# A change to a kernel

A Trainium2 kernel in raw Bass. Each change is traced through the code before it is run; then its result is given, and at the end why.

## The inputs

From the reference program:

~~~python
D_MODEL = 1024
BATCH = 1
SEQ = 1024
DEPTH = 1
CHUNK = 64
EPS = 1e-6
SSM_HEADS = 16
SSM_HEAD_DIM = 64
SSM_D_INNER = SSM_HEADS * SSM_HEAD_DIM
SSM_GROUPS = 2
SSM_STATE = 128
SSM_CONV = 4
SSM_XBC = SSM_D_INNER + 2 * SSM_GROUPS * SSM_STATE
GDN_HEADS = 8
GDN_DK = 128
GDN_DV = 128
GDN_KEY = GDN_HEADS * GDN_DK
GDN_VAL = GDN_HEADS * GDN_DV
GDN_CONV = 4
GDN_QKV = 2 * GDN_KEY + GDN_VAL
D_FF = 4 * D_MODEL
FFN_CONV = 3
PLE_DIM = 256
IN_SIZES = (SSM_D_INNER, SSM_XBC, SSM_HEADS, GDN_QKV, GDN_VAL, GDN_HEADS, GDN_HEADS, 2 * D_MODEL)
IN_SPLITS = tuple(sum(IN_SIZES[:j + 1]) for j in range(len(IN_SIZES) - 1))
D_IN = sum(IN_SIZES)
kernel_name = 'hybrid_ssd_deltanet_parallel_gated_block'
~~~

The reference program's inputs, by name, type and shape:

~~~text
x: float32 [1, 1024, 1024]
p: float32 [1, 1, 1024, 256]
g_mix_pre: float32 [1, 1024]
w_in: float32 [1, 1024, 8736]
conv_ssm_w: float32 [1, 4, 1536]
conv_ssm_b: float32 [1, 1536]
ssm_dt_bias: float32 [1, 16]
ssm_a_log: float32 [1, 16]
ssm_d: float32 [1, 16]
ssm_norm_g: float32 [1, 1024]
conv_gdn_w: float32 [1, 4, 3072]
gdn_dt_bias: float32 [1, 8]
gdn_a_log: float32 [1, 8]
gdn_norm_g: float32 [1, 128]
w_br_ssm: float32 [1, 1024, 1024]
w_br_gdn: float32 [1, 1024, 1024]
w_out: float32 [1, 1024, 1024]
g_mix_post: float32 [1, 1024]
g_ffn_pre: float32 [1, 1024]
w_ffn_gate: float32 [1, 1024, 4096]
w_ffn_up: float32 [1, 1024, 4096]
conv_ffn_w: float32 [1, 3, 4096]
conv_ffn_b: float32 [1, 4096]
w_ffn_down: float32 [1, 4096, 1024]
g_ffn_post: float32 [1, 1024]
w_ple_gate: float32 [1, 1024, 1024]
w_ple_proj: float32 [1, 256, 1024]
g_ple_post: float32 [1, 1024]
~~~

## The kernel

This version passes the check below. Parts that the changes do not touch are left out, as marked.

~~~python
import numpy as np
import concourse.bass as bass
from concourse import mybir
from concourse.alu_op_type import AluOpType as ALU
from contextlib import ExitStack
D_MODEL, SEQ = 1024, 1024
P = 128
KD = D_MODEL // P
NCH = SEQ // P
SSM_HEADS, SSM_HEAD_DIM, SSM_GROUPS = 16, 64, 2
HPG = SSM_HEADS // SSM_GROUPS
GDN_HEADS, GDN_DK = 8, 128
# ... lines 13 to 29 left out
def hybrid_block_kernel(nc, x, p, g_mix_pre, w_in, conv_ssm_w, conv_ssm_b, ssm_dt_bias, ssm_a_log, ssm_d, ssm_norm_g,
# ... lines 31 to 51 left out
    def sem(name):
        return ctx.enter_context(nc.semaphore(name))
    ident = sb("ident", [P, P])
    ones = sb("ones", [P, P])
# ... lines 56 to 75 left out
    ps = ctx.enter_context(nc.psum_tensor("ps", [P, 8, 512], f32))
    def buf(b):
        return ps[:, 2 * b:2 * b + 2, :].rearrange("p a n -> p (a n)")
# ... lines 79 to 145 left out
    sqs = sb("sqs", [P, KD, P], f32, ph2)
# ... lines 147 to 152 left out
    bs = sb("bs", [P, 2 * SSM_GROUPS, P], f32, ph2)
# ... lines 154 to 167 left out
    yrs = sqs[:, 0:SSM_GROUPS, :]
# ... lines 169 to 192 left out
    spill_c = spill.rearrange("j q t -> q j t")
    def weights_k(w):
        return w.rearrange("l (k q) n -> q (l k) n", q=P)
    consts_done = sem("consts_done")
    params_in = sem("params_in")
    hv_in = sem("hv_in")
    hv_done = sem("hv_done")
    x_in = [sem(f"x_in{i}") for i in range(4)]
    grow_in, d_in = sem("grow_in"), sem("d_in")
    x_sq, x_mean, x_fac, h_row = sem("x_sq"), sem("x_mean"), sem("x_fac"), sem("h_row")
    p_in = sem("p_in")
    xt_kept = sem("xt_kept")
    small_in = sem("small_in")
    raw_in = [sem(f"raw_in{i}") for i in range(2)]
    unit_begun = sem("unit_begun")
    pool_met, dve_met = sem("pool_met"), sem("dve_met")
    split_done = sem("split_done")
    tile_done = [sem(f"tile_done{i}") for i in range(NBUF)]
    tile_free = [sem(f"tile_free{i}") for i in range(NBUF)]
    pads_done = sem("pads_done")
    norm_rs = sem("norm_rs")
    norm_h = sem("norm_h")
    hi_done = sem("hi_done")
    lo_done = sem("lo_done")
    head_act = sem("head_act")
    head_dve = sem("head_dve")
    tm_dve = sem("tm_dve")
    tm_act = sem("tm_act")
    cum_kept = sem("cum_kept")
    conv_step = sem("conv_step")
    conv_out = sem("conv_out")
    spilled = [sem(f"spilled{i}") for i in range(2)]
    a_in = sem("a_in")
    a_dn, a_dq = ([sem(f"{n}{i}") for i in range(2)] for n in ("a_dn", "a_dq"))
    a_sq, a_sum, a_rs, a_qk, a_vt, a_bv, a_gram, a_seg, a_exp, a_gd, a_kt, a_kd = (
        sem(n) for n in ("a_sq", "a_sum", "a_rs", "a_qk", "a_vt", "a_bv", "a_gram", "a_seg", "a_exp", "a_gd", "a_kt", "a_kd"))
    kept_qk, kept_bk = sem("kept_qk"), sem("kept_bk")
    kept_d, kept_n = ([sem(f"{n}{i}") for i in range(2)] for n in ("kept_d", "kept_n"))
    blocks_in, sub_step, d_kept, tm_kept = sem("blocks_in"), sem("sub_step"), sem("d_kept"), sem("tm_kept")
    in_xbc, in_qk, in_bv, in_kd, in_mq, in_dec, in_z, in_g, in_nt, in_d = (
        sem(n) for n in ("in_xbc", "in_qk", "in_bv", "in_kd", "in_mq", "in_dec", "in_z", "in_g", "in_nt", "in_d"))
    ys_kept, yg_kept = sem("ys_kept"), sem("yg_kept")
    zeroed, seg_done, xd_ready, xcd_ready, s_ssm_dec, s_gdn_dec = (
        sem(n) for n in ("zeroed", "seg_done", "xd_ready", "xcd_ready", "s_ssm_dec", "s_gdn_dec"))
    r_done, h_done, xt_done, sc_done, ks_done, qs_done, off_done, vn_done, ds_done, o_done, diag_done, st_done, yt_done, \
        yssq_done, ot_done = (
            sem(n) for n in ("r_done", "h_done", "xt_done", "sc_done", "ks_done", "qs_done", "off_done", "vn_done", "ds_done",
# ... lines 240 to 245 stand in the diff
    y_c = y_cm.rearrange("j q t -> q j t")
    nb_c = nb_dram.rearrange("(c h b) (j i) -> c h b j i", h=GDN_HEADS, b=4, j=32)
    d_c = d_dram.rearrange("(c h b) (i j) -> c h b i j", h=2 * GDN_HEADS, b=4, i=32)
    d_rows = d_dram.rearrange("(m c k r) e -> m c k r e", m=2, c=4, k=2)
    N_CONST, N_PARAM_DMA = 15, 12
    def branch_weights(which, n):
        return weights_k((w_br_ssm, w_br_gdn)[which])[:, :, n * 256:(n + 1) * 256]
    y_in, mg_in, res_in, res4_in, out_kept = (
        [sem(f"{n}{i}") for i in range(2)] for n in ("y_in", "mg_in", "res_in", "res4_in", "out_kept"))
    p4_in, x1_kept = sem("p4_in"), sem("x1_kept")
    gated, mixed, acc_done, x1_step, x2_step, e_done, fin_step = (
        sem(n) for n in ("gated", "mixed", "acc_done", "x1_step", "x2_step", "e_done", "fin_step"))
    late_sum, late_ln = sem("late_sum"), sem("late_ln")
    sq_done, gelu_done, f_hi_done, p_hi_done, fconv, f_lo_done, p_lo_done = (
        sem(n) for n in ("sq_done", "gelu_done", "f_hi_done", "p_hi_done", "fconv", "f_lo_done", "p_lo_done"))
    block = ctx.enter_context(nc.Block())
    U_SMALL, U_PROJ = 0, 1
    O_XT = [0, 1, 2, 3, 18, 19, 22, 23]
    O_H = [4, 5, 6, 7, 10, 11, 14, 15]
    O_SMALL, O_XBC0 = 8, 9
    O_P, O_PAR = [26, 27], 30
    O_XBC = 33
    H_SLOTS = [(0, 0), (0, 1), (1, 0), (1, 1)]
    UNUSED = {0: 6, 1: 6, 3: 1}
    O_QKV = O_XBC + XBC_T
    O_TM = O_QKV + 16
    O_QKV1 = O_TM + 2
    O_CUM = O_QKV1 + 4
    O_QKV2 = O_CUM + 3
    O_A = O_QKV2 + 4
    MG_PLAIN = 3
    MG_MIX = MG_T - MG_PLAIN
    O_MG = O_A + 32
    O_MIX = O_MG + MG_PLAIN
    O_BRS = O_MIX + NBUF * MG_MIX
    U_BRS = 1 + N_SPILL
    U_A, U_MG, U_MIX = 1 + J_Z, 1 + J_MG, 1 + J_MG + MG_PLAIN
    def xbc_use(o0, n):
        return O_XBC0 if (o0, n) == (O_XBC, 0) else o0 + n
    PROJ = [("ssm", COL_XBC, 4, J_XS, O_XBC), ("ssm", COL_XBC + 4 * P, XBC_T - 4, J_XS + 4, O_XBC + 4),
            ("gdn", COL_QKV, 16, J_Q, O_QKV), ("gdn", COL_QKV + 16 * P, 4, J_V, O_QKV1),
            ("gdn", COL_QKV + 20 * P, 4, J_V + 4, O_QKV2)]
    A_BUF = O_A % NBUF
    assert A_BUF == 2
    def a_use(m):
        return A_BUF + m % 2, O_A // NBUF + m // 2
    def used_ahead(o, b):
# ... lines 293 to 310 left out
    def wait_buffer(eng, o0, n=0, it=None, per=0):
        b, c = uses(o0, n, it, per)
        if it is not None or c > 0:
            eng.wait_ge(tile_free[b], c)
        return b
# ... lines 316 to 329 left out
    def split_unit(pool, u0, n, it=None, per=0, k=KD):
# ... lines 331 to 349 left out
        nc.gpsimd.tensor_scalar(hi, raw, 1.0, 0.0, ALU.mult, ALU.add).then_inc(split_done, 1)
        pool.wait_ge(split_done, 2 * u + 1 if it is None else it * (2 * per) + (2 * u + 1))
        nc.gpsimd.tensor_tensor(lo, raw, hi.bitcast(f32), ALU.subtract).then_inc(split_done, 1)
    def pe_steps(pe, u, b, ks, mov, lo_from=None, begin=True):
        slot = u % 2
        for k in ks:
# ... lines 356 to 358 left out
            for half in range(2):
                o = ps[:, 2 * b + half, :]
                c = slice(half * 512, half * 512 + 512)
                first = nc.tensor.matmul(o, wh, mov[0][:, k, c], start=(k == 0), stop=False)
                if k == 0 and half == 0:
                    first.then_inc(unit_begun, 1)
                nc.tensor.matmul(o, wh, mov[1][:, k, c], start=False, stop=False)
                last = nc.tensor.matmul(o, wl, mov[0][:, k, c], start=False, stop=(k == KD - 1))
        if ks[-1] == KD - 1:
            last.then_inc(tile_done[b], 1)
    def pe_unit(pe, u0, o0, n, it=None, per=0, mov=None, ready=None, per_o=None):
# ... lines 370 to 372 left out
        pe_steps(pe, u, b, range(KD), mov, ready[1] if ready else None)
        return b
    def token_mean_by_dve(dve, stats, c, squares, n):
        ss, ms, inv, rs = stats
        dve.wait_ge(x_sq, squares)
        nc.vector.tensor_scalar(ms[:, c], ss[:, c], 1.0 / D_MODEL, EPS, ALU.mult, ALU.add).then_inc(x_mean, 1)
        dve.wait_ge(x_mean, n + 1)
        nc.vector.reciprocal(inv[:, c], ms[:, c]).then_inc(x_mean, 1)
    def token_refine_by_dve(dve, stats, c, factors, n):
# ... lines 382 to 387 left out
        nc.vector.tensor_scalar(inv[:, c], inv[:, c], -0.5, 1.5, ALU.mult, ALU.add).then_inc(x_mean, 1)
# ... lines 389 to 395 left out
    def head_softplus(dve):
# ... lines 397 to 403 left out
        then(v.tensor_scalar(r[2], r[1], 2.0, None, ALU.add))
# ... lines 405 to 408 left out
        for odd in (13, 11, 9, 7, 5, 3):
            then(v.scalar_tensor_tensor(out=r[1], in0=r[1], scalar=1.0 / odd, in1=r[3], op0=ALU.add, op1=ALU.mult))
        then(v.scalar_tensor_tensor(out=r[1], in0=r[1], scalar=1.0, in1=r[2], op0=ALU.add, op1=ALU.mult))
        then(v.tensor_scalar(r[0], r[0], 0.0, None, ALU.max))
        then(v.scalar_tensor_tensor(out=r[1], in0=r[1], scalar=2.0, in1=r[0], op0=ALU.mult, op1=ALU.add))
        assert step[0] == HEAD_SP
        dve.wait_ge(hv_done, 2)
        then(v.tensor_scalar(r[2], r[1], hv[:, 3:4], None, ALU.mult))
        assert step[0] == HEAD_L
    def by_chunk(ap):
        return ap.rearrange("p (c r) -> p c r", c=NCH)
    def tm_sources(dve):
        v = nc.vector
        dve.wait_ge(xt_kept, 48)
        b = wait_tile(dve, O_TM, 0)
        v.tensor_copy(tmh[:, :, TM_DT, :], by_chunk(buf(b))).then_inc(tile_free[b], 1)
        b = wait_tile(dve, O_TM, 1)
        v.tensor_copy(hrow[:, 0, :], buf(b)).then_inc(tile_free[b], 1)
        v.memset(hrow[:, 3, :], 0.0).then_inc(tm_dve, 1)
        dve.wait_ge(tile_free[b], uses(O_TM, 1)[1] + 1)
        dve.wait_ge(tm_dve, 1)
        v.tensor_copy(by_chunk(hrow[:, 3, :])[:, :, ROW_U:ROW_U + GDN_HEADS],
                      by_chunk(hrow[:, 0, :])[:, :, ROW_B:ROW_B + GDN_HEADS]).then_inc(tm_dve, 1)
    def tm_sums(dve):
        v = nc.vector
        b = wait_tile(dve, O_CUM, 0)
        v.tensor_copy(tmh[:, :, TM_CUM, :], by_chunk(buf(b))).then_inc(tile_free[b], 1)
        b = wait_tile(dve, O_CUM, 1)
        v.tensor_copy(hrow[:, 1, :], buf(b)).then_inc(tile_free[b], 1)
        b = wait_tile(dve, O_CUM, 2)
        v.tensor_copy(hrow[:, 2, :], buf(b)).then_inc(tile_free[b], 1)
        for i in (0, 2):
            b, c = uses(O_CUM, i)
            dve.wait_ge(tile_free[b], c + 1)
        v.tensor_tensor(tmh[:, :, TM_WD, :], by_chunk(hrow[:, 2, :]), tmh[:, :, TM_CUM, :], ALU.subtract).then_inc(tm_dve, 1)
    HA = GDN_HEADS // 2
    def bank(i, n=1):
        return ps[:, i:i + n, :].rearrange("p a n -> p (a n)")
    def heads_of(batch):
        return slice(batch * HA, batch * HA + HA)
    def wide(ap, n):
        return ap.unsqueeze(2).broadcast_to([P, ap.shape[1], n])
    GIVEN = {
        "sp": (a_in, a_dn[0], a_dn[1], a_dq[0], a_dq[1], in_xbc, in_qk, in_bv, in_kd, in_mq, in_dec, in_z, in_g, in_nt, in_d),
        "pool": (a_seg, seg_done, xd_ready, xcd_ready, s_ssm_dec, s_gdn_dec),
        "pe": (a_sum, a_gram, a_vt, a_kt, r_done, h_done, xt_done, sc_done, ks_done, qs_done, off_done, vn_done, ds_done, o_done,
               diag_done, st_done, yt_done, yssq_done, ot_done),
# ... lines 456 to 462 stand in the diff
            eng.sem_inc(s, 1)
    def after(eng, s, count):
        eng.wait_ge(s, count + 1)
    def tokens(c):
        return slice(c * P, c * P + P)
    def head_cols(c, at, n):
        return tmc[:, c, at:at + n]
    def flat(ap):
        return ap.rearrange("p h t -> p (h t)")
    def ready_to_mix(eng):
        a_ended(eng)
        for s in (kept_qk, kept_bk):
            after(eng, s, 16 * NCH)
        for i in range(2):
            after(eng, kept_d[i], 16 * NCH // 2)
            after(eng, kept_n[i], 64 * NCH // 2)
    def inverse_kept(eng):
        eng.wait_ge(d_kept, 2 * 16 * 8)
    def sp_mixer(sp):
        def block_load(m):
            if m < MG_T // 2:
                load_block(sp, w_in_k[:, :, COL_MG + 2 * P * m:COL_MG + 2 * P * m + 2 * P], (U_MG + 1) // 2, m)
            else:
                load_block(sp, branch_weights(0, m - MG_T // 2), (U_MG + 1) // 2, m)
        def load_qk(c):
            after(sp, ks_done, c * 2)
            after(sp, qs_done, c * 2)
            sp.dma_start(flat(qk[:, :, :]), gdn_in[c, 0]).then_inc(in_qk, 16)
        def load_bv(c):
            after(sp, r_step, c * 4)
            sp.dma_start(flat(bv[:, :, :]), gdn_in[c, 2, :, 0:1024]).then_inc(in_bv, 16)
        def load_xbc(c):
            after(sp, off_done, c)
            after(sp, xd_ready, c)
            after(sp, sc_done, c)
            sp.dma_start(xbc[:, :, :], spill_c[:, 0:XBC_T, tokens(c)]).then_inc(in_xbc, 16)
        def load_kd(c):
            after(sp, ds_done, c * 2)
            sp.dma_start(flat(kdec[:, :, :]), gdn_in[c, 2, :, 1024:2048]).then_inc(in_kd, 16)
        def load_mq(c):
            after(sp, o_done, c * 2)
            sp.dma_start(flat(mq[:, :, :]), gdn_in[c, 1, :, 0:1024]).then_inc(in_mq, 16)
        def load_dec(c):
            after(sp, diag_done, c * 2)
            sp.dma_start(dec[:, :, :], cum_rows[ROW_DT:ROW_DT + SSM_HEADS, tokens(c)].unsqueeze(0).broadcast_to([P, SSM_HEADS, P])
                         ).then_inc(in_dec, 16)
        def load_z(c):
            after(sp, y_mid, c * 2)
# ... lines 511 to 559 left out
    def pool_mixer(pool):
# ... lines 561 to 563 left out
        def decays(c):
# ... lines 565 to 568 left out
            g.tensor_tensor(dec[:, :, :], dec[:, :, :], m_incl[:, :].unsqueeze(1).broadcast_to([P, SSM_HEADS, P]), ALU.add
# ... lines 570 to 616 left out
    def pe_mixer(pe):
        t = nc.tensor
        PA, PB, PC = 2, 4, 6
        mov = (act_hi, act_lo)
        at = [0]
        def gemm(steps):
            for _ in range(steps):
# ... lines 624 to 627 left out
                pe_steps(pe, U_MIX + w, 0, range(k, k + 1), mov)
                at[0] += 1
        def by_head(pair, batch, lhs, rhs_of, done):
            for h in range(HA):
                hh = batch * HA + h
                last = t.matmul(bank(pair + batch)[:, h * P:(h + 1) * P], lhs(hh), rhs_of(hh), start=True, stop=True)
# ... lines 634 to 645 left out
        def x_rows_of(c):
            after(pe, in_xbc, c * 16 + 16)
            for k in range(KD):
                last = t.transpose(bank(PC, 2)[:, k * P:(k + 1) * P], xbc[:, k, :], ident[:, :])
            last.then_inc(xt_done, 1)
        def scores(c):
            for g in range(SSM_GROUPS):
                t.transpose(bank(PA)[:, g * P:(g + 1) * P], xbc[:, KD + g, :], ident[:, :])
            for g in range(SSM_GROUPS):
                last = t.matmul(bank(PA)[:, (2 + g) * P:(3 + g) * P], xbc[:, KD + g, :], xbc[:, KD + 2 + g, :], start=True, stop=True)
            last.then_inc(sc_done, 1)
        def diag(c, g):
            for i in range(HPG):
                h = g * HPG + i
                last = t.matmul(bank(PB, 2)[:, i * P:(i + 1) * P], dec[:, h, :],
# ... lines 661 to 664 left out
        def main(c, more):
# ... lines 666 to 670 left out
                by_head(PA, batch, lambda h: qk[:, 8 + h, :], lambda h: s_gdn[:, h, :], ks_done)
            after(pe, x_step, c * 6 + 6)
            for batch in range(2):
                by_head(PB, batch, lambda h: qk[:, h, :], lambda h: s_gdn[:, h, :], qs_done)
            after(pe, s_ssm_new, c)
            after(pe, yg_out, c)
            after(pe, x_scaled, c + 1)
            for g in range(SSM_GROUPS):
                last = t.matmul(bank(PC + g), xbc[:, KD + 2 + g, :], of_group(s_ssm, g), start=True, stop=True)
            last.then_inc(off_done, 1)
            gemm(steps[0])
            for batch in range(2):
                after(pe, r_step, c * 4 + (2 * batch + 2))
                by_head(PA, batch, lambda h: xinv[:, h, :], lambda h: rhs[:, h, :], vn_done)
            after(pe, m_ready, c * 2 + 2)
            after(pe, qs_scaled, c * 2 + 2)
            diag(c, 0)
            gemm(steps[1])
            after(pe, y_sum, c * 3 + 2)
            diag(c, 1)
            after(pe, in_kd, c * 16 + 16)
            for batch in range(2):
                after(pe, vn_copied, c * 2 + (batch + 1))
                by_head(PC, batch, lambda h: kdec[:, h, :], lambda h: rhs[:, h, :], ds_done)
            after(pe, in_mq, c * 16 + 16)
            for batch in range(2):
                by_head(PA, batch, lambda h: mq[:, h, :], lambda h: rhs[:, h, :], o_done)
            gemm(steps[2])
            after(pe, xcd_ready, c + 1)
            after(pe, s_gdn_new, c * 2 + 2)
            for g in range(SSM_GROUPS):
                last = t.matmul(bank(PC + g), bs[:, g, :], of_group(xcd, g), start=True, stop=True)
            last.then_inc(st_done, 1)
            after(pe, y_sum, c * 3 + 3)
            if more:
                invert_r(c + 1)
            after(pe, o_sum, c * 2 + 2)
            for k in range(KD):
                last = t.transpose(bank(PA, 2)[:, k * P:(k + 1) * P], ysum[:, k * P:(k + 1) * P], ident[:, :])
            last.then_inc(yt_done, 1)
            gemm(steps[3])
            after(pe, s_ssm_new, c + 1)
            if more:
                x_rows_of(c + 1)
                invert_h(c + 1, 0)
                after(pe, y_mid, c * 2 + 1)
                scores(c + 1)
# ... lines 718 to 727 stand in the diff
            gemm(steps[5])
            if more:
                invert_h(c + 1, 2)
            after(pe, o_normed, c + 1)
            after(pe, yrs_done, c * 2 + 1)
            for h in range(GDN_HEADS):
                last = t.transpose(bank(PC, 2)[:, h * P:(h + 1) * P], qs[:, h, :], ident[:, :])
            last.then_inc(ot_done, 1)
            gemm(steps[6])
        ready_to_mix(pe)
        pe.wait_ge(zeroed, 4)
        for b in range(1, NBUF):
            pe.wait_ge(tile_free[b], used_ahead(O_MIX, b))
        gemm(KD)
        invert_r(0)
        gemm(2)
        x_rows_of(0)
        invert_h(0, 0)
        gemm(2)
        scores(0)
        invert_h(0, 1)
        gemm(2)
        invert_h(0, 2)
        gemm(2)
        for c in range(NCH):
            main(c, c < NCH - 1)
        gemm(KD)
        assert at[0] == KD * MG_MIX
        for b in range(1, NBUF):
            pe.sem_inc(tile_done[b], MG_MIX)
    def act_mixer(act):
        a = nc.scalar.activation
        PA, PB, PC = 2, 4, 6
        def mg_evict(w):
            j = J_MG + MG_PLAIN + w
            count = used_ahead(O_MIX, 0) + w
            act.wait_ge(spilled[0], uses_spilled(J_MG + MG_PLAIN, 0) + 16 * w)
            act.wait_ge(tile_done[0], count + 1)
            a(ring_b[:, 0, :], buf(0), ACT.Sigmoid).then_inc(tile_free[0], 1)
            act.wait_ge(tile_free[0], count + 1)
            act.dma_start(spill[j], ring_b[:, 0, :]).then_inc(spilled[0], 16)
        def copy_r(c):
            for batch in range(2):
                after(act, r_done, c * 2 + batch + 1)
                after(act, h_done, c * 6)
                a(flat(rinv[:, heads_of(batch), :]), bank(PB + batch), ACT.Copy).then_inc(r_copied, 1)
        def copy_bs(c):
# ... lines 775 to 777 left out
            a(flat(bs[:, :, :]), bank(PA), ACT.Copy).then_inc(bs_copied, 1)
# ... lines 779 to 781 left out
        def main(c, more):
            for batch in range(2):
                after(act, vn_done, c * 2 + (batch + 1))
                a(flat(rhs[:, heads_of(batch), :]), bank(PA + batch), ACT.Copy).then_inc(vn_copied, 1)
# ... lines 786 to 788 left out
            after(act, y_out, c)
            a(sqs[:, :, :], qs[:, :, :], ACT.Square).then_inc(osq_done, 1)
            if more:
# ... lines 792 to 794 left out
            after(act, y_mid, c * 2 + 2)
            after(act, o_ssq, c + 1)
            a(sqs[:, :, :], yssm[:, :, :], ACT.Square).then_inc(ysq_done, 1)
            if more:
                copy_bs(c + 1)
            after(act, o_normed, c)
# ... lines 801 to 803 left out
            a(f, bank(PC)[:, 0:2 * P], ACT.Ln, scale=1.0 / 512, bias=eps_t[:, 0:1]).then_inc(yrs_done, 1)
# ... lines 805 to 808 left out
            if more:
                exp_dec(c + 1)
            after(act, y_out, c + 1)
            act.dma_start(y_c[:, 0:KD, tokens(c)], yssm[:, :, :]).then_inc(ys_kept, 16)
            after(act, yg_out, c + 1)
# ... lines 814 to 834 left out
        after(act, yg_out, NCH)
        for b in range(1, NBUF):
            act.sem_inc(tile_free[b], MG_MIX)
    def dve_mixer(dve):
        v = nc.vector
        PA, PB, PC = 2, 4, 6
# ... lines 841 to 843 left out
        def scale_x(c):
# ... lines 845 to 847 left out
            v.tensor_tensor(xc[:, :, :], hd(bank(PC, 2)), wide(head_cols(c, DT_D, SSM_HEADS), SSM_HEAD_DIM),
                            ALU.mult).then_inc(x_scaled, 1)
        def invert_x(c, nth):
            for batch in range(2):
# ... lines 852 to 855 left out
                v.tensor_tensor(xinv[:, h, :], hd(bank(PB + batch), HA), dd[:, 8 + h.start:8 + h.stop, :], ALU.add).then_inc(x_step, 1)
        def mix_scores(c):
            after(dve, dec_exp, c + 1)
            after(dve, bs_copied, c + 1)
            for g in range(SSM_GROUPS):
                s = bs[:, 2 + g, :].unsqueeze(1).broadcast_to([P, HPG, P])
                v.tensor_tensor(dec[:, g * HPG:(g + 1) * HPG, :], dec[:, g * HPG:(g + 1) * HPG, :], s, ALU.mult).then_inc(m_ready, 1)
        def add_diag(c, g):
            after(dve, diag_done, c * 2 + (g + 1))
            own = bank(PB, 2).rearrange("p (q b d) -> p q b d", q=HPG // 2, b=4)[:, :, 0:4:3, :]
            yg = ysum[:, g * 512:g * 512 + 512].rearrange("p (q b d) -> p q b d", q=HPG // 2, b=2)
            v.tensor_tensor(yg, own, yg, ALU.add).then_inc(y_sum, 1)
        def main(c, more):
            after(dve, in_bv, c * 16 + 16)
            after(dve, o_done, c * 2)
            for batch in range(2):
                h = heads_of(batch)
                after(dve, ks_done, c * 2 + (batch + 1))
                v.tensor_tensor(rhs[:, h, :], hd(bank(PA + batch), HA), wide(head_cols(c, EXP_U + h.start, HA), P),
                                ALU.mult).then_inc(r_step, 1)
                after(dve, r_step, c * 4 + (2 * batch + 1))
                v.tensor_tensor(rhs[:, h, :], bv[:, h, :], rhs[:, h, :], ALU.subtract).then_inc(r_step, 1)
            for batch in range(2):
                h = heads_of(batch)
                after(dve, qs_done, c * 2 + (batch + 1))
                after(dve, ot_done, c)
                v.tensor_tensor(qs[:, h, :], hd(bank(PB + batch), HA), wide(head_cols(c, EXP_A + h.start, HA), P),
                                ALU.mult).then_inc(qs_scaled, 1)
            after(dve, off_done, c + 1)
            after(dve, yt_done, c)
            v.tensor_tensor(hd(ysum[:, :]), hd(bank(PC, 2)), wide(head_cols(c, EXP_D, SSM_HEADS), SSM_HEAD_DIM),
                            ALU.mult).then_inc(y_sum, 1)
            after(dve, y_sum, c * 3 + 1)
            add_diag(c, 0)
            add_diag(c, 1)
            for batch in range(2):
                h = heads_of(batch)
                after(dve, ds_done, c * 2 + (batch + 1))
                after(dve, s_gdn_dec, c * 2 + (batch + 1))
                v.tensor_tensor(s_gdn[:, h, :], hd(bank(PC + batch), HA), s_gdn[:, h, :], ALU.add).then_inc(s_gdn_new, 1)
            after(dve, qs_scaled, c * 2 + 2)
            for batch in range(2):
                h = heads_of(batch)
                after(dve, o_done, c * 2 + (batch + 1))
                v.tensor_tensor(qs[:, h, :], hd(bank(PA + batch), HA), qs[:, h, :], ALU.add).then_inc(o_sum, 1)
            after(dve, st_done, c + 1)
            after(dve, s_ssm_dec, c + 1)
            v.tensor_tensor(s_ssm[:, :, :], hd(bank(PC, 2)), s_ssm[:, :, :], ALU.add).then_inc(s_ssm_new, 1)
            after(dve, osq_done, c + 1)
            after(dve, orst_done, c * 2)
            v.reduce_sum(orst[:, :], sqs[:, :, :], mybir.AxisListType.X).then_inc(o_ssq, 1)
            after(dve, yt_done, c + 1)
            after(dve, xd_ready, c + 1)
            v.tensor_tensor(yssm[:, :, :], hd(bank(PA, 2), 8), yssm[:, :, :], ALU.add).then_inc(y_mid, 1)
            after(dve, y_mid, c * 2 + 1)
            after(dve, in_z, c * 16 + 16)
# ... lines 912 to 917 stand in the diff
            v.tensor_tensor(qs[:, :, :], qs[:, :, :], wide(orst[:, :], P), ALU.mult).then_inc(o_normed, 1)
            if more:
                invert_x(c + 1, 2)
            after(dve, yrs_done, c * 2 + 2)
            for_g = yssm[:, :, :].rearrange("p (g k) t -> p g k t", g=SSM_GROUPS)
            rs_g = yrs.unsqueeze(2).broadcast_to([P, SSM_GROUPS, 4, P])
            v.tensor_tensor(for_g, for_g, rs_g, ALU.mult).then_inc(y_out, 1)
            after(dve, ot_done, c + 1)
            after(dve, in_g, c * 16 + 16)
            v.scalar_tensor_tensor(out=gt[:, :, :], in0=bank(PC, 2).rearrange("p (h d) -> p h d", h=8), scalar=pcol("gdn_norm_g"),
                                   in1=gt[:, :, :], op0=ALU.mult, op1=ALU.mult).then_inc(yg_out, 1)
            if more:
                mix_scores(c + 1)
        scale_x(0)
        for nth in range(3):
            invert_x(0, nth)
        mix_scores(0)
        inverse_kept(dve)
        for c in range(NCH):
            main(c, c < NCH - 1)
    A_START = [15, 27, 40, 55, 70, 85, 100, 116]
    A_AT = [(s, s + 3 + (c > 0), s + 8 + (c > 0), s + 11 + (c > 0)) for c, s in enumerate(A_START)]
    def pe_a(pe):
        t = nc.tensor
        mov = (act_hi, act_lo)
        def sums(c):
            for i in range(2):
                pe.wait_ge(tile_free[i], O_A // NBUF + 1)
            for i, at in enumerate((8, 0)):
                after(pe, a_sq, 2 * c + i + 1)
                if i == 0:
                    after(pe, a_gd, 4 * c)
                else:
                    after(pe, a_kd, c)
                for half in range(2):
                    last = t.matmul(bank(2 * i + half), ones[:, :], flat(sqn_a[:, at + 4 * half:at + 4 * half + 4, :]),
                                    start=True, stop=True)
                last.then_inc(a_sum, 1)
        def v_rows(c):
            after(pe, a_in, 16 * c + 16)
            after(pe, a_rs, 4 * c + 1)
            for h in range(GDN_HEADS):
                last = t.transpose(bank(0, 2)[:, h * P:(h + 1) * P], qkv_a[:, 16 + h, :], ident[:, :])
            last.then_inc(a_vt, 1)
        def gram(c):
            after(pe, a_qk, 2 * c + 2)
            for batch in range(2):
# ... lines 965 to 968 left out
                for i in range(HA):
                    h = batch * HA + i
                    last = t.matmul(bank(2 - 2 * batch, 2)[:, i * 2 * P:(i + 1) * 2 * P].rearrange("p (a t) -> p a t", a=2),
                                    qkn_a[:, 8 + h, :], qkn_a[:, h:h + 9:8, :], start=True, stop=True)
                last.then_inc(a_gram, 1)
        def k_rows(c):
            after(pe, a_gd, 4 * c + 2)
            for h in range(GDN_HEADS):
                last = t.transpose(bank(2, 2)[:, h * P:(h + 1) * P], qkn_a[:, 8 + h, :], ident[:, :])
# ... lines 978 to 982 left out
        for step in range(16 * KD + 1):
            for what, c in at_step.get(step, []):
                what(c)
            if step < 16 * KD:
# ... lines 987 to 991 left out
                pe_steps(pe, U_A + m, b, range(k, k + 1), mov)
    def act_a(act):
# ... lines 994 to 1008 left out
        def norms(c):
            for k, at in enumerate((8, 0)):
                after(act, a_sum, 2 * c + k + 1)
                a(flat(sqn_a[:, at:at + 8, :]), bank(2 * k, 2), ACT.Ln, bias=eps_t[:, 0:1]).then_inc(a_rs, 1)
# ... lines 1013 to 1038 left out
    def dve_a(dve):
# ... lines 1040 to 1050 left out
        for c in range(NCH):
# ... lines 1052 to 1054 left out
            v.tensor_tensor(bk_a[:, 0], hd(bank(0, 2)), wide(col(c, BETA_U), P), ALU.mult).then_inc(a_bv, 1)
# ... lines 1056 to 1062 left out
            for batch in range(2):
                of = bank(2 - 2 * batch, 2).rearrange("p (h a t) -> p h a t", h=HA, a=2)
# ... lines 1065 to 1073 left out
            v.tensor_tensor(bk_a[:, 1], hd(bank(2, 2)), wide(col(c, WD_A), P), ALU.mult).then_inc(a_kd, 1)
# ... lines 1075 to 1079 left out
    def pool_a(pool):
# ... lines 1081 to 1083 left out
        for m in range(2 * NCH):
# ... lines 1085 to 1098 left out
            g.tensor_tensor(d, d, mask[:, :].unsqueeze(1).broadcast_to([P, GDN_HEADS, P]), ALU.add).then_inc(a_seg, 1)
# ... lines 1100 to 1156 left out
    def substitute(dve, m, steps):
# ... lines 1158 to 1163 left out
        for step in range(*steps):
# ... lines 1165 to 1170 left out
            else:
# ... lines 1172 to 1177 left out
                else:
                    ins = v.tensor_tensor(below, below, x[:, 0:r, 0:j], ALU.add)
# ... lines 1180 to 1187 left out
    U_BRG, U_WO, U_F0 = U_BRS + 8, U_BRS + 16, U_BRS + 32
    U_F1 = U_F0 + 8
# ... lines 1190 to 1192 left out
    O_BRG, O_WO = O_BRS + 8, O_BRS + 16
    O_WO_PAIR = [[O_WO + i for i in (0, 1, 2, 3)], [O_WO + i for i in (4, 6, 7, 9)]]
    O_N1, O_N2 = O_WO + 5, O_WO + 8
    O_F0 = O_WO + 10
    O_F1 = O_F0 + 4
# ... lines 1198 to 1253 left out
    L_Y, L_MIX, L_FFN, L_X2 = KD, 3 * KD, 4 * KD, 5 * KD
# ... lines 1255 to 1327 left out
    def pool_tail(pool):
        for n in range(1, 32):
            split_unit(pool, U_BRS, n)
        def first_split():
            for n in range(8):
                split_unit(pool, U_F0, n)
# ... lines 1334 to 1345 left out
    def pe_half(pe, u, dst, half, mov, lo_from=None):
        slot = u % 2
        pe.wait_ge(split_done, 2 * u + 2)
        for k in range(KD):
            if lo_from is not None:
                pe.wait_ge(lo_done, lo_from(k))
            wh, wl = (w[:, slot, k * P:(k + 1) * P] for w in (w_hi, w_lo))
            first = nc.tensor.matmul(dst, wh, mov[0][:, k, in_half(half)], start=(k == 0), stop=False)
            if k == 0:
                first.then_inc(unit_begun, 1)
            nc.tensor.matmul(dst, wh, mov[1][:, k, in_half(half)], start=False, stop=False)
            last = nc.tensor.matmul(dst, wl, mov[0][:, k, in_half(half)], start=False, stop=(k == KD - 1))
        return last
    def pe_sum(pe, dst, name, h):
        pe.wait_ge(acc_done, adds_before(name, h))
        acc = acc_of(name, h)
        for i in range(2):
            last = nc.tensor.matmul(dst, ones[:, :], acc[:, in_half(i)], start=(i == 0), stop=(i == 1))
        return last
    def pe_short(pe, u, o, it, pu, po, mov_hi, mov_lo):
        slot = u % 2
        pe.wait_ge(split_done, at_it(it, 2 * pu, 2 * u + 2))
        wh, wl = (w[:, slot, :].rearrange("p (k n) -> p k n", k=2) for w in (w_hi, w_lo))
        for n in range(4):
            b = wait_buffer(pe, o, n, it, po)
            for k in range(2):
                for half in range(2):
                    dst = ps[:, 2 * b + half, :]
                    c = slice(half * 512, half * 512 + 512)
                    first = nc.tensor.matmul(dst, wh[:, k, n * P:(n + 1) * P], mov_hi[:, k, c], start=(k == 0), stop=False)
                    if n == 0 and k == 0 and half == 0:
                        first.then_inc(unit_begun, 1)
                    nc.tensor.matmul(dst, wh[:, k, n * P:(n + 1) * P], mov_lo[:, k, c], start=False, stop=False)
                    last = nc.tensor.matmul(dst, wl[:, k, n * P:(n + 1) * P], mov_hi[:, k, c], start=False, stop=(k == 1))
            last.then_inc(tile_done[b], 1)
    def pe_tail(pe):
        mov = (act_hi3, act_lo3)
        for u0, o0, base, y in ((U_BRS, O_BRS, L_Y, mov), (U_BRG, O_BRG, L_Y + KD, (act_hi, act_lo))):
            with pe.Fori(0, 2) as it:
                for n in range(4):
                    pe_unit(pe, u0, o0, n, it, 4, mov=y, ready=(lo_done, base) if n == 0 else None)
        def lone_sum(o, name, h):
            b = wait_buffer(pe, o)
            pe_sum(pe, ps[:, 2 * b, :], name, h).then_inc(tile_done[b], 1)
        def wo_pair(h, m):
            b = wait_buffer(pe, O_WO_PAIR[h][m])
            for i in range(2):
                last = pe_half(pe, U_WO + 8 * h + 2 * m + i, ps[:, 2 * b + i, :], h, mov,
                               (lambda k: L_MIX + k + 1) if h + m + i == 0 else None)
            last.then_inc(tile_done[b], 1)
        for m in range(4):
            wo_pair(0, m)
        wo_pair(1, 0)
        lone_sum(O_N1, "n1", 0)
        wo_pair(1, 1)
        wo_pair(1, 2)
        lone_sum(O_N2, "n2", 0)
        wo_pair(1, 3)
# ... lines 1404 to 1414 stand in the diff
                    pe.wait_ge(late_ln, 4 - n)
                if n == 2:
                    pe.wait_ge(late_ln, 2)
                last = pe_half(pe, U_F0 + 4 + n, ps[:, 2 * bufs[n] + 1, :], 1, mov,
                               (lambda k: L_FFN + 4 + k // 2 + 1) if n == 0 else None)
                last.then_inc(tile_done[bufs[n]], 1)
        def gu(it, g, u, q, o):
            for n in range(GU_U):
                pe_unit(pe, u, o, n, it, PU, mov=mov, per_o=PO)
        def dn(it, g, u, q, o):
            pe.wait_ge(f_lo_done, at_it(it, 4, 2 * g + 2))
            for n in range(DN_U):
                pe_short(pe, u + n, o + 4 * n, it, PU, PO, f_hi[:, g % 2], f_lo[:, g % 2])
        ffn_steps(pe, first_gu, gu, dn)
        def last_dn_pair(h, m):
            g = FFN_GROUPS - 1
            u = U_LAST + m // 2
            b = wait_buffer(pe, O_LAST_PAIR[h][m])
            pe.wait_ge(split_done, 2 * u + 2)
            wh, wl = (w[:, u % 2, :].rearrange("p (k n) -> p k n", k=2) for w in (w_hi, w_lo))
            fh, fl = f_hi[:, g % 2], f_lo[:, g % 2]
            for i in range(2):
                dst = ps[:, 2 * b + i, :]
                c = slice((2 * m + i) % 4 * P, (2 * m + i) % 4 * P + P)
                for k in range(2):
                    first = nc.tensor.matmul(dst, wh[:, k, c], fh[:, k, in_half(h)], start=(k == 0), stop=False)
                    if h == 0 and m == 0 and i == 0 and k == 0:
                        first.then_inc(unit_begun, 1)
                    mid = nc.tensor.matmul(dst, wh[:, k, c], fl[:, k, in_half(h)], start=False, stop=False)
                    last = nc.tensor.matmul(dst, wl[:, k, c], fh[:, k, in_half(h)], start=False, stop=(k == 1))
            last.then_inc(tile_done[b], 1)
        pe.wait_ge(f_lo_done, D_FF // P)
        for m in range(4):
            last_dn_pair(0, m)
        last_dn_pair(1, 0)
        last_dn_pair(1, 1)
        pe.wait_ge(tile_done[uses(O_LAST_PAIR[1][1], 0)[0]], uses(O_LAST_PAIR[1][1], 0)[1] + 1)
        pe.sem_inc(unit_begun, 1)
        lone_sum(O_N3[0], "n3", 0)
        last_dn_pair(1, 2)
        last_dn_pair(1, 3)
        pe.wait_ge(p_lo_done, 2)
        for j in range(8):
            u = U_PP + j // 4
            b = wait_buffer(pe, O_PP_TILE[j])
            pe.wait_ge(split_done, 2 * u + 2)
            wh, wl = (w[:, u % 2, :].rearrange("p (k n) -> p k n", k=2) for w in (w_hi, w_lo))
            c = slice(j % 4 * P, j % 4 * P + P)
            for k in range(2):
                for half in range(2):
                    dst = ps[:, 2 * b + half, :]
# ... lines 1466 to 1473 left out
        def pg_pair(h, m):
            b = wait_buffer(pe, O_PG_PAIR[h][m])
            for i in range(2):
                last = pe_half(pe, U_PG + 8 * h + 2 * m + i, ps[:, 2 * b + i, :], h, mov,
# ... lines 1478 to 1502 left out
    def act_tail(act):
# ... lines 1504 to 1513 left out
        def factor(name, h, o):
            b = wait_tile(act, o)
            rs = rs_of(name, h)
            a(rs, ps[:, 2 * b, :], ACT.Ln, scale=1.0 / D_MODEL, bias=eps_t[:, 0:1]).then_inc(tile_free[b], 1)
            act.wait_ge(tile_free[b], uses(o, 0)[1] + 1)
            a(rs, rs, ACT.Exp, scale=-0.5).then_inc(norm_rs, 1)
        def late_factor(name, nth):
            b, _ = uses(O_F0, 3 - nth)
            rs = rs_of(name, 1)
            act.wait_ge(late_sum, nth + 1)
            a(rs, ps[:, 2 * b + 1, :], ACT.Ln, scale=1.0 / D_MODEL, bias=eps_t[:, 0:1]).then_inc(late_ln, 1)
# ... lines 1525 to 1544 left out
        def wo_out(h, m):
# ... lines 1546 to 1550 left out
            for i in range(2):
                out = a(tile3[:, 2 * m + i, in_half(h)], ps[:, 2 * b + i, :], ACT.Copy, scale=pcol("g_mix_post", 2 * m + i))
# ... lines 1553 to 1576 left out
        act.wait_ge(lo_done, L_FFN + KD)
# ... lines 1578 to 1588 left out
        ffn_steps(act, lambda: gu(None, 0, U_F0, Q_F0, O_F0), gu, lambda *_: None)
# ... lines 1590 to 1652 left out
        a(e_rs[:, :], ones[:, 0:4], ACT.Sqrt).then_inc(x_fac, 1)
# ... lines 1654 to 1666 left out
    def dve_tail(dve):
        v = nc.vector
        def square_sum(name, h, m):
# ... lines 1670 to 1674 left out
            v.tensor_tensor(acc, acc, squares_of(name)[:, i % 2, :], ALU.add).then_inc(acc_done, 1)
        def scale_add(t, gname, rs, h, step, add):
            dve.wait_ge(norm_rs, RS_COUNT[rs, h])
            for k in range(KD):
                v.scalar_tensor_tensor(out=t[:, k, in_half(h)], in0=t[:, k, in_half(h)], scalar=pcol(gname, k),
                                       in1=rs_of(rs, h), op0=ALU.mult, op1=ALU.mult).then_inc(step, 1)
                if k in (3, 5, 7):
                    dve.wait_ge(step, 12 * h + STEP[f"S{k - 2}"])
                    add(h, (k - 3) // 2, 12 * h)
            dve.wait_ge(step, 12 * h + STEP["S7"])
            add(h, 3, 12 * h)
# ... lines 1686 to 1706 left out
        for j in range(8):
# ... lines 1708 to 1711 left out
            v.tensor_tensor(tile3[:, j, :], tile3[:, j, :], ring3[:, j % 2, :], ALU.add).then_inc(mixed, 1)
# ... lines 1713 to 1717 left out
        def out_norm(h):
            def add(m):
                dve.wait_ge(x1_step, 8 * h + X1_STEP[f"A{m}"] - (2 if m < 3 else 1))
                v.tensor_tensor(pair_of(tile3, h, m), pair_of(tile3, h, m), pair_of(res3, h, m), ALU.add).then_inc(x1_step, 1)
# ... lines 1722 to 1726 left out
            for m in range(4):
                v.tensor_tensor(pair_of(tile3, h, m), pair_of(tile3, h, m), rs, ALU.mult).then_inc(x1_step, 1)
                if m:
                    add(m - 1)
            add(3)
        def h_low(h, m):
            dve.wait_ge(hi_done, L_FFN + 4 * h + m + 1)
            v.tensor_tensor(pair_of(act_lo3, h, m), by_two(ring3[:, m % 2, :]), pair_of(act_hi3, h, m).bitcast(f32),
                            ALU.subtract).then_inc(lo_done, 1)
        def ffn_norm(h):
            dve.wait_ge(norm_rs, RS_COUNT["n2", h])
            for m in range(4):
                if m >= 2:
                    dve.wait_ge(lo_done, L_FFN + 4 * h + m - 1)
# ... lines 1741 to 1759 left out
        dve.wait_ge(lo_done, L_FFN + 4)
        ffn_norm(1)
        dve.wait_ge(lo_done, L_FFN + KD)
        v.memset(xin3[:, 0:2], 0.0).then_inc(pads_done, 1)
        dve.wait_ge(pads_done, 3)
        def gu(it, g, u, q, o):
            for i in range(2):
# ... lines 1767 to 1774 left out
                v.tensor_scalar(fa[:, i, :], xin3[:, 2:2 + SEQ], col_of("conv_ffn_w", 2 * 32 + t), col_of("conv_ffn_b", t),
                                ALU.mult, ALU.add).then_inc(fconv, 1)
                for tap in (1, 0):
                    dve.wait_ge(fconv, at_it(it, 12, 3 * t + 2 - tap))
                    v.scalar_tensor_tensor(out=fa[:, i, :], in0=xin3[:, tap:tap + SEQ], scalar=col_of("conv_ffn_w", tap * 32 + t),
                                           in1=fa[:, i, :], op0=ALU.mult, op1=ALU.add).then_inc(fconv, 1)
# ... lines 1781 to 1791 left out
        def dn(it, g, u, q, o):
            for j in range(8):
# ... lines 1794 to 1797 left out
                else:
                    v.tensor_tensor(tile3[:, j, :], buf(b), tile3[:, j, :], ALU.add).then_inc(tile_free[b], 1)
        ffn_steps(dve, lambda: gu(None, 0, U_F0, Q_F0, O_F0), gu, dn)
# ... lines 1801 to 1803 left out
        def dn_add(h, m):
            b = wait_tile(dve, O_LAST_PAIR[h][m])
            v.tensor_tensor(pair_of(tile3, h, m), by_two(buf(b)), pair_of(tile3, h, m), ALU.add).then_inc(tile_free[b], 1)
# ... lines 1807 to 1812 left out
        def x2_add(h, m, base):
            i = 4 * h + m
            dve.wait_ge(res4_in[i % 2], 16 * (i // 2 + 1))
            v.tensor_tensor(pair_of(tile3, h, m), pair_of(tile3, h, m), by_two(res4[:, i % 2, :]), ALU.add).then_inc(x2_step, 1)
# ... lines 1817 to 1828 left out
        def fin_add(h, m, base):
            v.tensor_tensor(pair_of(pj, h, m), pair_of(pj, h, m), pair_of(tile3, h, m), ALU.add).then_inc(fin_step, 1)
# ... lines 1831 to 1849 left out
        for t in range(4):
            b = wait_tile(dve, O_X2T[t])
            v.scalar_tensor_tensor(out=e_rows(t), in0=e_rows(t), scalar=e_rs[:, t:t + 1], in1=by_two(buf(b)),
                                   op0=ALU.mult, op1=ALU.add).then_inc(fin_step, 1)
# ... lines 1854 to 1900 left out
    def _(pool):
        g = nc.gpsimd
        give(pool, "pool")
        inits = [g.memset(w_raw[:, 0, :], 0.0), g.memset(stage[:, :, :], 0.0), g.memset(hv[:, 0:1], 1.0),
                 g.memset(hv[:, 1:4], 0.0), g.memset(ones[:, :], 1.0), g.memset(ident[:, :], 0.0),
# ... lines 1906 to 1924 left out
    def _(pe):
# ... lines 1926 to 1948 left out
        def first_half(u, o, half, between):
# ... lines 1950 to 1952 left out
            for k in range(KD):
# ... lines 1954 to 1956 left out
                o_half, c = ps[:, 2 * b + half, :], slice(half * 512, half * 512 + 512)
# ... lines 1958 to 1985 left out
        mov = (act_hi, act_lo)
        def unit(it, n, j0, o0):
            if j0 or n:
                pe_unit(pe, 1 + j0, o0, n, it, 4, mov=mov)
# ... lines 1990 to 1994 left out
        for kind, col, tiles, j0, o0 in PROJ:
# ... lines 1996 to 2003 left out
            if j0 == J_V:
# ... lines 2005 to 2007 left out
                for half in range(2):
                    c = slice(half * 512, half * 512 + 512)
                    nc.tensor.matmul(ps[:, 2 * b + half, :], tri[:, :], lg[:, c], start=True, stop=False)
                    last = nc.tensor.matmul(ps[:, 2 * b + half, :], ident[:, :], lb[:, c], start=False, stop=True)
# ... lines 2012 to 2019 left out
                for half in range(2):
                    c = slice(half * 512, half * 512 + 512)
                    last = nc.tensor.matmul(ps[:, 2 * b + half, :], ones[:, :], lg[:, c], start=True, stop=True)
                last.then_inc(tile_done[b], 1)
        pe_a(pe)
        pe_unit(pe, U_MG, O_MG, 0, mov=mov)
# ... lines 2026 to 2028 left out
        for m in range(1, MG_PLAIN):
            pe_unit(pe, U_MG, O_MG, m, mov=mov)
# ... lines 2031 to 2117 left out
    def _(dve):
# ... lines 2119 to 2164 left out
        for kind, col, tiles, j0, o0 in PROJ:
            wname, nt, t0 = ("conv_ssm_w", XBC_T, j0) if kind == "ssm" else ("conv_gdn_w", QKV_T, j0 - J_Q)
            def conv(it, n):
# ... lines 2168 to 2179 left out
                v.tensor_scalar(ring_a[:, slot, :], xin[:, slot, 3:3 + SEQ], col_of(wname, 3 * nt + t0 + n),
                                col_of("conv_ssm_b", t0 + n) if kind == "ssm" else None,
                                ALU.mult, *([ALU.add] if kind == "ssm" else [])).then_inc(conv_step, 1)
                for tap in (2, 1, 0):
                    step = 4 * j + 3 - tap
                    dve.wait_ge(conv_step, step if it is None else it * 16 + step)
                    v.scalar_tensor_tensor(out=ring_a[:, slot, :], in0=xin[:, slot, tap:tap + SEQ],
                                           scalar=col_of(wname, tap * nt + t0 + n), in1=ring_a[:, slot, :],
                                           op0=ALU.mult, op1=ALU.add).then_inc(conv_step, 1)
# ... lines 2189 to 2218 left out
~~~

## The check

Each version is built for the chip and then run in the instruction-level simulator with its race detector on. The run must end, and the outputs must be finite and agree with the reference within bounds. A version can fail by a data race, a semaphore race, a deadlock, NaN or inf, wrong values, a read of memory that it has not written, or a refusal by the build. The simulator fills memory that was never written with NaN and refuses most reads of bytes that still belong to an earlier tile. The race detector takes semaphore waits and drains, with what follows from them, as order. Queue order serves between TensorE's matmuls and transposes, except in the row-tile case below; on another engine it does not order a compute instruction's write after an earlier compute instruction's read, whatever the distance. It also counts as data races, when nothing orders them, two engines on one PSUM bank and 32-partition quadrant, reads included; two matmuls from different row tiles of one tiling mode into one bank and quadrant; and two Pool instructions in which different Q7 cores both read or both write the same 16 partitions, the cores being counted from each operand's start partition. A wait on an engine's compute instruction covers its earlier compute instructions. Most reads of SBUF or PSUM bytes last written under another tensor's name are refused, padding included.

## Change 1, to the kernel above

~~~diff
--- before.py
+++ after.py
@@ -240,6 +240,7 @@
                              "o_done", "diag_done", "st_done", "yt_done", "yssq_done", "ot_done"))
     r_copied, bs_copied, dec_exp, vn_copied, osq_done, ysq_done, orst_done, yrs_done = (
         sem(n) for n in ("r_copied", "bs_copied", "dec_exp", "vn_copied", "osq_done", "ysq_done", "orst_done", "yrs_done"))
+    y_pairs = sem("y_pairs")
     x_scaled, m_ready, x_step, r_step, qs_scaled, y_sum, s_gdn_new, o_sum, s_ssm_new, o_ssq, y_mid, o_normed, y_out, yg_out = (
         sem(n) for n in ("x_scaled", "m_ready", "x_step", "r_step", "qs_scaled", "y_sum", "s_gdn_new", "o_sum", "s_ssm_new",
                          "o_ssq", "y_mid", "o_normed", "y_out", "yg_out"))
@@ -456,7 +457,7 @@
         "act": (a_sq, a_rs, a_exp, kept_qk, kept_bk, kept_d[0], kept_d[1], kept_n[0], kept_n[1],
                 r_copied, bs_copied, dec_exp, vn_copied, osq_done, ysq_done, orst_done, yrs_done, ys_kept, yg_kept),
         "dve": (a_qk, a_bv, a_gd, a_kd, x_scaled, m_ready, x_step, r_step, qs_scaled, y_sum, s_gdn_new, o_sum, s_ssm_new, o_ssq,
-                y_mid, o_normed, y_out, yg_out),
+                y_mid, o_normed, y_out, yg_out, y_pairs),
     }
     def give(eng, name):
         for s in GIVEN[name]:
@@ -718,10 +719,10 @@
             gemm(steps[4])
             if more:
                 after(pe, x_scaled, c + 2)
-            after(pe, ysq_done, c + 1)
+            after(pe, y_pairs, c + 1)
             for g in range(SSM_GROUPS):
-                for k in range(4):
-                    last = t.matmul(bank(PC)[:, g * P:(g + 1) * P], ones[:, :], sqs[:, 4 * g + k, :], start=(k == 0), stop=(k == 3))
+                for k in range(2):
+                    last = t.matmul(bank(PC)[:, g * P:(g + 1) * P], ones[:, :], sqs[:, 4 * g + k, :], start=(k == 0), stop=(k == 1))
             last.then_inc(yssq_done, 1)
             if more:
                 invert_h(c + 1, 1)
@@ -912,6 +913,10 @@
             v.tensor_tensor(yssm[:, :, :], yssm[:, :, :], zt[:, :, :], ALU.mult).then_inc(y_mid, 1)
             if more:
                 scale_x(c + 1)
+            after(dve, ysq_done, c + 1)
+            by_group = sqs[:, :, :].rearrange("p (g k) t -> p g k t", g=SSM_GROUPS)
+            v.tensor_tensor(by_group[:, :, 0:2, :], by_group[:, :, 0:2, :], by_group[:, :, 2:4, :], ALU.add).then_inc(y_pairs, 1)
+            if more:
                 invert_x(c + 1, 0)
                 invert_x(c + 1, 1)
             after(dve, orst_done, c * 2 + 2)
@@ -1404,11 +1409,11 @@
         def first_gu():
             bufs = [uses(O_F0, n)[0] for n in range(4)]
             for n in range(4):
+                wait_buffer(pe, O_F0, n)
+                pe_half(pe, U_F0 + n, ps[:, 2 * bufs[n], :], 0, mov, (lambda k: L_FFN + k // 2 + 1) if n == 0 else None)
                 if n == 0:
                     wait_buffer(pe, O_F0, 3)
                     pe_sum(pe, ps[:, 2 * bufs[3] + 1, :], "n1", 1).then_inc(late_sum, 1)
-                wait_buffer(pe, O_F0, n)
-                pe_half(pe, U_F0 + n, ps[:, 2 * bufs[n], :], 0, mov, (lambda k: L_FFN + k // 2 + 1) if n == 0 else None)
             pe_sum(pe, ps[:, 2 * bufs[2] + 1, :], "n2", 1).then_inc(late_sum, 1)
             for n in range(4):
                 if n >= 2:
~~~

### Trace

**Step 1. Hunks in order.**
- Hunk 1 creates one semaphore, `y_pairs`.
- Hunk 2 puts `y_pairs` in the `"dve"` list of `GIVEN`.
- Hunk 3 (PE `main`) replaces `after(pe, ysq_done, c + 1)` with `after(pe, y_pairs, c + 1)`. Each group sums two blocks of `sqs` instead of four into `bank(PC)`, which is bank 6.
- Hunk 4 (DVE `main`) adds, after `scale_x(c + 1)`, a wait on `ysq_done` and an in-place add inside `sqs`. `invert_x(c + 1, 0)` and `invert_x(c + 1, 1)` keep their `more` guard.
- Hunk 5 (`first_gu`) moves the half-1 "n1" sum and its `wait_buffer(pe, O_F0, 3)` from before the n = 0 `pe_half` to after it.

**Step 2. The counts of `y_pairs`.** `give` runs `eng.sem_inc(s, 1)` over the list, and `after` waits for `count + 1`. The base is therefore 1, raised by the DVE, which is also the only later incrementer. For c = 0 PE waits for 2, for c = 3 it waits for 5, and for c = 7 it waits for 9. The add stands outside `if more`, so it runs eight times and ends at 9. The counts agree, and one engine makes every increment. On the number of semaphores, the printed lists come to roughly 155, against the 256 on the core, of which some are reserved. Some declarations may be in omitted lines.

**Step 3. Does the arithmetic cover the same blocks?** `sqs` is [128, 8, 128] in f32. The rearrangement with g = 2 gives k = 4. `by_group[:, :, 0:2, :]` is blocks 0, 1, 4, 5, and `2:4` is blocks 2, 3, 6, 7. After the add, block 0 holds 0+2, block 1 holds 1+3, block 4 holds 4+6 and block 5 holds 5+7. PE reads `sqs[:, 4 * g + k, :]` for k = 0, 1, so it reads 0, 1 and then 4, 5. `start=(k == 0), stop=(k == 1)` closes each group before the next opens in bank 6. A completed sum does not suffer when the second `start` clears the bank's bits, since nothing accumulates onto it again. The sums are the same to within rounding.

**Step 4. Is the new operand legal?** The output and first input are the identical pattern, and the second input is disjoint from them, so no shifted overlap arises. Both SBUF inputs start at partition 0. The Vector page's different-quadrant case, which can hang, is therefore not created. Three free dimensions fit, as in `for_g`, and here k and t also merge.

**Step 5. Orders on `sqs`.**
- ACT writes it with `a(sqs[:, :, :], yssm[:, :, :], ACT.Square).then_inc(ysq_done, 1)`, and the DVE waits `after(dve, ysq_done, c + 1)` before the add.
- Is the DVE's own earlier read by `reduce_sum` ordered before this write? Queue order would not serve. The read raises `o_ssq`, ACT waits `after(act, o_ssq, c + 1)` before the Square, and the DVE waits for the Square. That chain orders it.
- PE reads after `y_pairs`. It no longer waits on `ysq_done` directly, but the DVE add stands behind it, so earlier ACT work is still ordered before PE.
- ACT's `Ln` writes `yrs`, which is blocks 0 and 1. Its wait is in omitted lines 801 to 803. It must already follow `yssq_done`, because it reads bank 6, and `yssq_done` follows `y_pairs`.
- The next chunk's Square of `qs` waits `after(act, y_out, c)`. `y_out` is issued by the DVE after the add, so the reads of blocks 2, 3, 6, 7 are covered.

**Step 6. Can the DVE's earlier wait close a cycle?** At c = 0 the DVE now needs `ysq_done` at 2 before `invert_x(1, 0)`. ACT needs `y_mid` at 3 and `o_ssq` at 2, and both are issued earlier on the DVE. Between the two Squares ACT has omitted lines 792 to 794, the first of them under `if more`. If they hold `copy_r(1)`, its `r_done` comes from `invert_r(c + 1)`, which PE issues before `yt_done`, and the DVE has already waited for `yt_done`. PE reaches the pair sums after `invert_h(c + 1, 0)`, `scores(c + 1)` and `x_scaled` at c + 2, all before `invert_h(c + 1, 1)`. `scale_x(c + 1)` precedes the new wait, so `x_scaled` is available. A middle trip, c = 3, runs the same way. At c = 7 the guarded calls vanish and the add remains. No printed edge runs from `ysq_done` back to `invert_x(c + 1, 0)`.

**Step 7. `first_gu`, buffers and banks.** From `A_BUF == 2`, O_A is 2 mod 4, so O_MIX is 1, O_WO is 1 and O_F0 is 3. The F0 buffers are 3, 0, 1, 2. The n = 0 half goes to bank 6 and the moved "n1" sum goes to bank 5, so the banks differ. Buffer 2 is last used by `wo_pair(1, 3)` at O_WO + 9, and `wait_buffer(pe, O_F0, 3)` still precedes the sum. Later writes into bank 5 wait for `late_ln` at 1 when n = 3. `late_sum` still rises to 1 for "n1" and then 2 for "n2", matching `late_factor`'s `nth + 1`.

**Step 8. `first_gu`, the order of waits.** The n = 0 `pe_half` waits `lo_done` up to L_FFN + 4, which is all four `h_low(0, m)`. The "n1" sum now waits behind them.
- Do those lows need the half-1 factor? `ffn_norm(0)` waits `RS_COUNT["n2", 0]`, which comes from `lone_sum(O_N2, "n2", 0)`, already issued. `h_low` then waits `hi_done` from ACT.
- A cycle would need ACT to run `late_factor("n1", 0)`, or the DVE to run `out_norm(1)`, before the half-0 highs and lows finish. The ACT order (1553 to 1576) and the DVE calls (1741 to 1759) are left out.
- The printed part shows only `dve.wait_ge(lo_done, L_FFN + 4)` before `ffn_norm(1)`. Half 0 needs nothing from half 1 by data, so no printed line closes a cycle.

**Step 9. Does the delayed read of `acc_of("n1", 1)` meet an overwrite?** A half-1 "n2" sum would need `out_norm(1)` first, which needs the half-1 factor, then `late_ln` and `late_sum`. The read is complete by then. `unit_begun` now counts U_F0 before that read, but no printed writer of the accumulator relies on it.

**Step 10. Weighing.** The pairing is sound in counts, values and order. The riskiest new access is the DVE's in-place write of `sqs` after its own `reduce_sum` read. It is closed by `after(dve, ysq_done, c + 1)` together with ACT's wait on `o_ssq`. The remaining doubt is a deadlock in `first_gu`, should unseen ACT or DVE lines put the half-1 "n1" factor ahead of half 0's lows. No printed line shows that, so the forecast is a pass.

Verdict before the run: it passes the check (chance of passing: 66 in 100).

### Result

The version passed the check. It also gave the right result on a Trainium2 chip.

## Why change 1 passed

A near version deadlocked:

~~~text
DeadlockException: Deadlock detected!
simulate(): machine quiescent with 30 timeline(s) still parked — deadlock:
  core 0 I-10179: parked on SemWait { wait: SyncWait { sync_type: semaphore, id: 203, ant_name: Some("yssq_done"), wait_mode: sem_ge_imm, wait_value: Some(2), wait_reg: None }, receive_overhead_ns: 8 }
  core 0 I-12055: parked on SemWait { wait: SyncWait { sync_type: semaphore, id: 191, ant_name: Some("h_done"), wait_mode: sem_ge_imm, wait_value: Some(10), wait_reg: None }, receive_overhead_ns: 7 }
[cut]
~~~

From that version to this one:

~~~diff
--- before.py
+++ after.py
@@ -458,5 +458,5 @@
                 r_copied, bs_copied, dec_exp, vn_copied, osq_done, ysq_done, orst_done, yrs_done, ys_kept, yg_kept),
         "dve": (a_qk, a_bv, a_gd, a_kd, x_scaled, m_ready, x_step, r_step, qs_scaled, y_sum, s_gdn_new, o_sum, s_ssm_new, o_ssq,
-                y_mid, o_normed, y_out, yg_out),
+                y_mid, o_normed, y_out, yg_out, y_pairs),
     }
     def give(eng, name):
~~~

The place where this could most easily have broken is the base of the new semaphore. `after` waits for `count + 1`, and the 1 comes from `give`, which runs `eng.sem_inc(s, 1)` over the names in `GIVEN`. The DVE raises `y_pairs` once per chunk, so `after(pe, y_pairs, c + 1)` needs 2 at c = 0. The line `y_mid, o_normed, y_out, yg_out, y_pairs),` supplies the first of those two.

The near version differs in that line alone. There `y_pairs` reaches only 1 after the add of chunk 0, while PE waits for 2. The DVE's second add would follow chunk 0's remaining work. That work waits on `yrs_done`, which needs PE's `yssq_done`, so the cycle closes. The message shows the consequences: one instruction is parked on `yssq_done` at 2, the value of chunk 0, and one on `h_done` at 10, that is `c * 6 + 3 + 1` for c = 1, the count that `invert_h(c + 1, 1)` would begin to supply after the blocked wait. PE's own parked wait is not in the printed part, so that it stands on `y_pairs` is likely rather than shown.

The rule comes from the code: a wait through `after` counts from the initial increment.

The trace in hindsight. Step 2 decided it: base 1 from `give`, one increment per chunk, 9 at the end. Steps 3 and 5 close the values and the accesses to `sqs`: paired blocks 0+2, 1+3, 4+6, 5+7, and the `o_ssq` to `ysq_done` chain before the in-place add. Steps 5 and 6 rested partly on left-out ACT lines, step 7 on the left-out buffer functions, and steps 8 and 9 on the left-out order of ACT and DVE in the tail. The pass settles the doubt over a deadlock in `first_gu` for the simulator, and the stated chip result shows that this version also ran correctly there.

To carry over. When a change adds a semaphore that is waited on through a helper with an offset, check that the semaphore is also in the list that supplies the offset, and count the first trip's increments against its wait.
